# A change to a kernel

A Trainium2 kernel in Tile. Each change is traced through the code before it is run; then its result is given, and at the end why.

## The inputs

From the reference program:

~~~python
D_MODEL = 1024
BATCH = 1
SEQ = 1024
DEPTH = 2
GRID_W = 64
CTX_LEN = 256
N_MIXERS = 2
N_LRU_LAYERS = (DEPTH + 1) // 2
N_ATTN_LAYERS = DEPTH // 2
LRU_WIDTH = D_MODEL
LRU_BLOCKS = 8
LRU_BLOCK_W = LRU_WIDTH // LRU_BLOCKS
CONV_W = 4
LRU_C = 8.0
HEAD_DIM = 128
N_HEADS = D_MODEL // HEAD_DIM
N_KV_HEADS = 2
GROUP = N_HEADS // N_KV_HEADS
WINDOW = 128
QBLOCK = 128
QKV_WIDTH = (N_HEADS + 2 * N_KV_HEADS) * HEAD_DIM
ROPE_BASE = 10000.0
N_EXPERTS = 16
EXPERT_FF = 1024
CAPACITY_FACTOR = 2
NORM_EPS = 1e-6
NEG_INF = -1e30
kernel_name = "hybrid_rglru_swa_ecmoe_diffusion"
_drawn_inputs = setup_inputs
def setup_inputs(seed: int = 0) -> dict:
    key = jax.random.key(seed)
    ks = jax.random.split(key, 24)
    f32 = jnp.float32
    nrm = lambda k, shape, s: jax.random.normal(k, shape, f32) * s
    u = jax.random.uniform(ks[12], (N_LRU_LAYERS, 2, LRU_WIDTH), f32, minval=0.9, maxval=0.999)
    p = u ** (1.0 / LRU_C)
    lru_lambda = jnp.log(p) - jnp.log1p(-p)
    return {
        "x": nrm(ks[0], (BATCH, SEQ, D_MODEL), 1.0),
        "c": nrm(ks[1], (BATCH, D_MODEL), 1.0),
        "ctx": nrm(ks[2], (BATCH, CTX_LEN, D_MODEL), 1.0),
        "c_ctx": nrm(ks[3], (D_MODEL,), 1.0),
        "ada_w": nrm(ks[4], (DEPTH, D_MODEL, 6 * D_MODEL), 0.5 * D_MODEL ** -0.5),
        "ada_b": nrm(ks[5], (DEPTH, 6 * D_MODEL), 0.02),
        "norm1_g": 1.0 + nrm(ks[6], (DEPTH, D_MODEL), 0.02),
        "norm2_g": 1.0 + nrm(ks[7], (DEPTH, D_MODEL), 0.02),
        "lru_w_in": nrm(ks[8], (N_LRU_LAYERS, D_MODEL, 2 * LRU_WIDTH), D_MODEL ** -0.5),
        "lru_conv_w": nrm(ks[9], (N_LRU_LAYERS, CONV_W, LRU_WIDTH), CONV_W ** -0.5),
        "lru_conv_b": nrm(ks[10], (N_LRU_LAYERS, LRU_WIDTH), 0.02),
        "lru_gate_w": nrm(ks[11], (N_LRU_LAYERS, 2, LRU_BLOCKS, LRU_BLOCK_W, 2 * LRU_BLOCK_W), LRU_BLOCK_W ** -0.5),
        "lru_gate_b": nrm(ks[13], (N_LRU_LAYERS, 2, LRU_BLOCKS, 2 * LRU_BLOCK_W), 0.02),
        "lru_lambda": lru_lambda,
        "lru_w_out": nrm(ks[14], (N_LRU_LAYERS, LRU_WIDTH, D_MODEL), LRU_WIDTH ** -0.5),
        "attn_w_qkv": nrm(ks[15], (N_ATTN_LAYERS, D_MODEL, QKV_WIDTH), D_MODEL ** -0.5),
        "attn_sink": nrm(ks[16], (N_ATTN_LAYERS, N_HEADS), 0.5),
        "attn_w_o": nrm(ks[17], (N_ATTN_LAYERS, N_HEADS * HEAD_DIM, D_MODEL), (N_HEADS * HEAD_DIM) ** -0.5),
        "moe_router": nrm(ks[18], (DEPTH, D_MODEL, N_EXPERTS), D_MODEL ** -0.5),
        "moe_w_gate": nrm(ks[19], (DEPTH, N_EXPERTS, D_MODEL, EXPERT_FF), D_MODEL ** -0.5),
        "moe_w_up": nrm(ks[20], (DEPTH, N_EXPERTS, D_MODEL, EXPERT_FF), D_MODEL ** -0.5),
        "moe_w_down": nrm(ks[21], (DEPTH, N_EXPERTS, EXPERT_FF, D_MODEL), EXPERT_FF ** -0.5),
        "final_g": 1.0 + nrm(ks[22], (D_MODEL,), 0.02),
    }
def setup_inputs(seed=0):
    import zlib
    import numpy as np
    out = dict(_drawn_inputs(seed))
    spreads = {}
    factors = {'norm1_g': 4.123, 'norm2_g': 7.689, 'lru_gate_b': 8.0, 'attn_sink': 8.0, 'final_g': 2.856}
    for name, (base, spread) in spreads.items():
        noise = np.random.default_rng([zlib.crc32(name.encode()), seed]).standard_normal(out[name].shape)
        drawn = base * np.exp(spread * noise) if base else spread * noise
        out[name] = __import__('jax').numpy.asarray(drawn.astype(out[name].dtype))
    for name, factor in factors.items():
        out[name] = (out[name] * factor).astype(out[name].dtype)
    return out
~~~

## The kernel

This version passes the check below. Parts that the changes do not touch are left out, as marked.

~~~python
import math
from contextlib import ExitStack
import numpy as np
import concourse.bass as bass
import concourse.tile as tile
from concourse import mybir
from concourse._compat import with_exitstack
F32 = mybir.dt.float32
F32R = mybir.dt.float32r
BF16 = mybir.dt.bfloat16
I32 = mybir.dt.int32
AF = mybir.ActivationFunctionType
OP = mybir.AluOpType
# ... lines 14 to 16 left out
P = 128
D = 1024
KT = 8
SEQ = 1024
CTX = 256
NTOK = SEQ + CTX
NE = 16
# ... lines 24 to 29 left out
A_AT = (2, 3, 5)
X_AT = (3, 4, 5)
class Stream:
    def __init__(self, nc):
        self.nc = nc
        self.src = []
# ... lines 36 to 40 left out
    def add_pool(self, pool, bufs, upto=1 << 30, tag="raw"):
# ... lines 42 to 44 left out
    def fill(self, gate=None):
        while self.loaded < (self.limit or len(self.src)):
# ... lines 47 to 55 left out
            self.nc.sync.dma_start(t, self.src[i])
            self.tile[i] = t
            p[2].append(i)
            self.loaded += 1
    def borrow(self, key, dt=F32R):
        p = next(p for p in self.pools if len(p[2]) < p[1])
        p[2].append(key)
        return p[0].tile([P, 2048], dt, name=str(key), tag=p[4])
    def get(self, i):
        if i >= self.loaded:
            self.fill()
        return self.tile[i]
    def done(self, i):
        for p in self.pools:
            if i in p[2]:
                p[2].remove(i)
        self.done_n.add(i)
        self.fill()
class Ring:
    def __init__(self, *pools):
        self.pools, self.n = pools, {}
    def tile(self, shape, dt, name=None, tag=None, bufs=4):
        n = self.n[tag] = self.n.get(tag, -1) + 1
        k = n % 4 == 3
        return self.pools[k].tile(shape, dt, name=name, tag=tag, bufs=1 if k else 3)
class Parts:
    def __init__(self, tc, es, name, groups, **kw):
        self.of = {}
        for i, tags in enumerate(groups):
            pool = es.enter_context(tc.tile_pool(name=f"{name}{i}", bufs=1, **kw))
            for t in tags.split():
                self.of[t] = pool
        self.last = pool
    def tile(self, shape, dt, name=None, tag=None, **kw):
        return self.of.get(tag, self.last).tile(shape, dt, name=name, tag=tag or name, **kw)
@with_exitstack
def hybrid_kernel(ctx: ExitStack, tc: tile.TileContext, I, out, dbg=None, stop=None):
    nc = tc.nc
    dbg = dbg or {}
    PE, ACT, DVE, POOL = nc.tensor, nc.scalar, nc.vector, nc.gpsimd
# ... lines 96 to 98 left out
    HL = [dram.tile([SEQ, D], F32, name=f"hl{i}") for i in range(2)]
# ... lines 100 to 102 left out
    KD = dram.tile([CTX // P, P, 2, P], F32, name="kd")
    VD = dram.tile([NTOK // P, P, 256], F32, name="vd")
    QT = dram.tile([KT, P, NH, P], F32, name="qt")
    RT = {(l, u): dram.tile([2, D], F32, name=f"rt{l}_{u}") for l in range(2) for u in range(6)}
    cst = ctx.enter_context(tc.tile_pool(name="cst", bufs=1))
    def const(name, shape, dt=F32, src=None, pool=cst, q=None):
        t = pool.tile(shape, dt, name=name, tag=name)
        (q or POOL).dma_start(t, src if src is not None else I[name])
        return t
    st = Stream(nc)
    raw0 = ctx.enter_context(tc.tile_pool(name="raw0", bufs=4))
    st.add_pool(raw0, 4)
    ids = {}
    def plan(key, aps):
        ids[key] = ids.get(key, []) + list(range(len(st.src), len(st.src) + len(aps)))
        st.src.extend(aps)
    def plan_ada(l, u, upto=4):
        plan(("ada", l, u), [I["ada_w"][l, u, c] for c in range(len(ids.get(("ada", l, u), [])), upto)])
# ... lines 121 to 133 left out
    for b in range(L):
        for lu in LRU_FILL.get(b, []):
# ... lines 136 to 141 left out
    def moe_order():
        yield 0, 0
        yield 1, 0
        for e in range(NE):
            last = [(2, e), (1, e + 1)]
            if e + 1 < NE:
                yield 0, e + 1
            for m, x in last if e + 2 < NE else last[::-1]:
                if x < NE:
                    yield m, x
    def plan_moe(l):
        for m, e in moe_order():
            plan(("moe", l, e, m), [I["moe_w"][l, e, m, c] for c in range(4)])
    plan_moe(0)
    plan(("qkv",), [I["w_qkv"][c] for c in range(6)])
    plan(("wo", 1), [I["w_o"][c] for c in range(4)])
    plan(("z1",), [ZT[1][:, :, 0:2 * P].rearrange("b p t -> p b t")])
    plan_ada(1, 5)
    plan_moe(1)
    plan(("fin",), [XR[1][c * 2 * P:(c + 1) * 2 * P].rearrange("(t p) d -> p t d", p=P) for c in range(4)])
    def split(h, l, src):
        ACT.activation(h, src, AF.Copy)
        DVE.tensor_tensor(l, src, h.bitcast(F32), OP.subtract)
    def mm3(o, h, l, wh, wl, n, start, stop):
        cuts = [(a, min(a + 512, n)) for a in range(0, n, 512)]
        for a, b in cuts:
            PE.matmul(o[:, a:b], h, wh[:, a:b], start=start, stop=False)
        for a, b in cuts:
            PE.matmul(o[:, a:b], h, wl[:, a:b], start=False, stop=False)
        for a, b in cuts:
            PE.matmul(o[:, a:b], l, wh[:, a:b], start=False, stop=stop)
    def std_of(pool, ss):
        r = pool.tile([P, 1], F32, name="rstd", tag="rstd", bufs=3)
        ACT.activation(r, ss, AF.Sqrt, scale=1.0 / D, bias=epst)
        return r
    def rstd_of(pool, ss):
# ... lines 178 to 180 left out
    def transpose4(pool, src, c0, tag):
        tp = pool.tile([P, 512], F32, name="tp", tag=tag, bufs=2)
        for q in range(4):
            PE.transpose(tp[:, q * P:(q + 1) * P], src[:, c0 + q * P:c0 + (q + 1) * P], ident)
        return tp
    def v4(t):
        return t.rearrange("p (a b) -> p a b", a=4)
    lcol = const("lcol", [P, NB, 11], q=nc.sync)
    st.limit = 1
# ... lines 190 to 192 left out
    st.limit = None
    st.fill()
    late_c = []
    def late(name, shape, dt=F32):
        t = cst.tile(shape, dt, name=name, tag=name)
        late_c.append((t, I[name]))
# ... lines 199 to 203 left out
    slots = {"l": late("slotl", [P, P, KT], BF16), "c": late("slotc", [P, P, 2], BF16)}
    quarter = late("quarter", [P, 1])
    scol = cst.tile([P, KT, 32], F32, name="scol")
    epst = cst.tile([P, 1], F32, name="epst")
    DVE.memset(epst, EPS)
    warm = cst.tile([P, 1], F32, name="warm")
    def ada_steps(l, u, psum, tag, bufs=2):
        ps = psum.tile([P, 512], F32, name=f"ada{l}_{u}", tag=tag, bufs=bufs)
        bias = ada_bias.pop((l, u), None)
        if bias is None:
            bias = cst.tile([P, 2, 256], F32, name="adab", tag="adab", bufs=1)
            ACT.dma_start(bias, I["ada_b"][l, u])
        for c, i in enumerate(ids[("ada", l, u)]):
            w = st.get(i)
            for q in range(2):
                kt = 2 * c + q
                for j in range(4):
                    PE.matmul(ps[32 * j:32 * j + 32, 0:256], scol[:, kt, :],
                              w[:, q * 1024 + j * 256:q * 1024 + (j + 1) * 256],
                              start=(kt == 0), stop=(kt == KT - 1))
            st.done(i)
# ... lines 225 to 229 left out
        if (l, u) not in ((0, 0), (0, 1)):
            for row in range(2):
                POOL.dma_start(RT[l, u][row].rearrange("(j n) -> j n", j=4), r[row:P:32])
# ... lines 233 to 236 left out
    def ada_unit(*a):
        for _ in ada_steps(*a):
            pass
        return ada_res[0]
    def load_row(pool, name, l, u, row, tag=None):
        t = pool.tile([P, D], F32, name=name, tag=tag or name)
        POOL.dma_start(t, RT[l, u][row].partition_broadcast(P))
        return t
    route_c = {}
    def route_load(l):
        rt = cst.tile([P, KT, 32], F32, name=f"router{l}", tag="router")
        POOL.dma_start(rt, I["router"][l])
        cols = cst.tile([P, 2, 2, KT], F32, name=f"rcol{l}", tag="rcol")
        for row in range(2 if l == 0 else 1):
            for k, u in ((0, 4), (1, 3)):
                POOL.dma_start(cols[:, row, k], RT[l, u][row].rearrange("(k p) -> p k", p=P))
# ... lines 253 to 255 left out
    xbp = es_x.enter_context(tc.tile_pool(name="xbp", bufs=1))
# ... lines 257 to 267 left out
    g1c = const("g1c", [P, KT], src=I["norm1_c"])
    identb = late("identb", [P, P], BF16)
    psX = lps.tile([P, 3, 512], F32, name="psx", tag="psx")
    psY = lps.tile([P, 3, 512], F32, name="psy", tag="psy")
    junk = xbp.tile([P, 2 * NTOK], BF16, name="junk", tag="xh")[:, 0:D]
# ... lines 273 to 275 left out
    def x_tile(i):
        return st.get(ids[("x", i // 2)][0])[:, (i % 2) * D:(i % 2 + 1) * D]
# ... lines 278 to 283 left out
        DVE.tensor_scalar(dg[i], ident, r, None, op0=OP.mult)
    def x_turn(i):
        for hh in range(2):
            tp = lps.tile([P, 512], F32, name="tp", tag="misc", bufs=2)
# ... lines 288 to 305 left out
    def proj(ps, w, kts, chunks=(0, 1, 2)):
        h, l = w
        for kt in kts:
# ... lines 309 to 319 left out
    def mod_cols(half):
        res = ada_res[0]
        tp = lps.tile([P, 512], F32, name="tpm", tag="misc", bufs=2)
# ... lines 323 to 325 left out
        k0 = half * 4
        g = g1c[:, k0:k0 + 4].rearrange("p (j s) -> p s j", s=2)
        for row in (1, 0):
# ... lines 329 to 331 left out
    def mod(kts, n):
        a, b = CH[n]
        row = 1 if n == 0 else 0
        kts = list(kts)
        for k, kt in enumerate(kts + [None, None]):
# ... lines 337 to 349 left out
        def tile(*_, **__):
            return psY[:, 2]
# ... lines 352 to 361 left out
        DVE.tensor_scalar(lt[1], lt[0], 2.0, None, op0=OP.add)
# ... lines 363 to 373 left out
        DVE.tensor_scalar(lt[3], lam, 0.0, 8.0, op0=OP.min, op1=OP.mult)
# ... lines 375 to 381 left out
    for _ in range(4):
# ... lines 383 to 396 left out
    for _ in lams:
# ... lines 398 to 400 left out
    for _ in ada:
# ... lines 402 to 456 left out
    def conv_high(b):
        s = state[b]
        s["xh"] = xbp.tile([P, NTOK], F32R, name="xh", tag="xh")
        s["xl"] = xbp.tile([P, NTOK], F32R, name="xl", tag="xl")
# ... lines 461 to 463 left out
        DVE.tensor_tensor(s["xl"], s["xc"][:, 0:N], s["xh"].bitcast(F32), OP.subtract)
# ... lines 465 to 542 left out
    for _ in ada02:
# ... lines 544 to 591 left out
    def out_setup(l, tiles, zpool, get_w, last=None):
        o = Out()
        o.l, o.tiles, o.get_w, o.zpool, o.last = l, tiles, get_w, zpool, last
# ... lines 595 to 598 left out
        o.ps = Parts(tc, o.es, f"pp{l}", ("acc0", "acc1", "acc2", "tp"), space=PSUM)
        o.zpool = zpool or p
        o.rows, o.logits, o.z, o.x, o.acc, o.h2, o.hT, o.part, o.stage = {}, {}, {}, {}, {}, {}, {}, {}, {}
        o.ra, o.rc, o.rstd, o.seen, o.wait, o.fill = {}, {}, {}, set(), [], None
        for kd in {t[0] for t in tiles}:
# ... lines 604 to 607 left out
    def out_rows(o, kd):
        row = 1 if kd == "c" else 0
        for nm, u in (("g1", 2), ("A", 4), ("B", 3)):
            o.rows[kd, nm] = load_row(o.p, f"row{kd}{nm}", o.l, u, row, tag=f"row{nm}")
    def out_router(o, kd):
        row = 1 if kd == "c" else 0
# ... lines 614 to 618 left out
        for kt in range(KT):
# ... lines 620 to 624 left out
        kd, i, c = o.tiles[n]
# ... lines 626 to 633 left out
        kd, i, c = o.tiles[n]
# ... lines 635 to 644 left out
    def out_prod(o, n, kts):
        kts = [kt for kt in kts if (n, kt) not in o.seen]
        o.seen.update((n, kt) for kt in kts)
# ... lines 648 to 651 left out
        for kt in kts:
            h, lo = (zh[:, kt], zl[:, kt]) if kt < o.nz[n] else [t[:, c:c + P] for t in o.last[kt]]
# ... lines 654 to 656 left out
        kd, i, c = o.tiles[n]
# ... lines 658 to 664 left out
        kd, i, c = o.tiles[n]
# ... lines 666 to 673 left out
    def out_route(o, n, stage):
# ... lines 675 to 677 left out
        kd, i, c = o.tiles[n]
# ... lines 679 to 696 left out
        else:
            lo = o.ps.tile([P, 512], F32, name="lo", tag="tp", bufs=2)
# ... lines 699 to 731 left out
    def out_last(o, fill):
        n = len(o.tiles) - 1
        kd, i, c = o.tiles[n]
        halves = [slice(0, 512), slice(512, D)]
# ... lines 736 to 745 left out
        tp = transpose4(o.ps, x, 0, "tp")
        ACT.activation(hT[:, 0:4], v4(tp), AF.Copy)
        tp = transpose4(o.ps, x, 512, "tp")
# ... lines 749 to 762 left out
        o.wait, o.fill = [lambda c=c: finish(c) for c in halves], fill
    def softmax(o, kd, t0, t1, aff=None):
# ... lines 765 to 777 left out
    def topk_steps(o, kd, T, cap):
        p, ps, logits = o.p, o.ps, o.logits[kd]
        Q = T * 16
        f = lambda nm, sh, dt=F32, bufs=1: p.tile(sh, dt, name=nm + kd, tag="tk" + nm, bufs=bufs)
        pst = lambda nm: ps.tile([P, 512], F32, name=nm, tag="tp", bufs=2)
        xp, cm = xperm, cmat
        aff = (o.aff if kd == "l" else softmax(o, kd, 0, T))[:, 0:T]
        wait = lambda: o.wait.pop(0)() if o.wait else None
        yield
        tp = pst("tka")
# ... lines 788 to 800 left out
        src = [aT[:, c] for c in parts]
# ... lines 802 to 853 left out
        DVE.tensor_scalar(gt, aT, thr, 0.0, op0=OP.is_gt, op1=OP.add, accum_out=cnt[:, 0:1])
        DVE.tensor_scalar(eq, aT, thr, 0.0, op0=OP.is_equal, op1=OP.add, accum_out=cnt[:, 1:2])
        DVE.tensor_copy(cnb[:, 0:2], cnt)
        es_ = f("es", [P, P])[0:Q]
        DVE.tensor_tensor_scan(es_, one, eq, 0.0, op0=OP.mult, op1=OP.add)
        yield
        tp = pst("tkc")
# ... lines 861 to 864 left out
        DVE.scalar_tensor_tensor(eq, es_, bud, eq, op0=OP.is_le, op1=OP.mult)
        DVE.tensor_tensor(gt, gt, eq, OP.add)
        DVE.tensor_tensor_scan(es_, one, gt, 0.0, op0=OP.mult, op1=OP.add)
        DVE.tensor_copy(cnb[:, 2:3], es_[:, P - 1:P])
        yield
        tp = pst("tkd")
        PE.matmul(tp[0:Q, 0:1], cm[0:Q, 1, 0:Q], cnb[:, 2:3], start=True, stop=True)
        DVE.tensor_copy(bud, tp[0:Q, 0:1])
        DVE.scalar_tensor_tensor(es_, es_, bud, gt, op0=OP.add, op1=OP.mult)
        yield
        tp = pst("tke")
# ... lines 876 to 882 left out
        for _ in topk_steps(o, "l", KT, 128):
# ... lines 884 to 887 left out
    def moe_split(l):
# ... lines 889 to 891 left out
        def upto(k):
            while todo and todo[-1][0] <= k:
                kk, (m, e, c) = todo.pop()
                i = ids[("moe", l, e, m)][c]
                w = st.get(i)
                pool, nb = (wspl, 4) if l == 0 else (wspA, 3)
                h = pool.tile([P, 2, D], F32R, name="wh", tag="wh", bufs=nb)
                lo = pool.tile([P, 2, D], F32R, name="wl", tag="wl", bufs=nb)
                split(h, lo, w.rearrange("p (a b) -> p a b", a=2))
                sp[kk] = (h, lo)
                if l == 1:
                    st.done(i)
        return {v: k for k, v in enumerate(order)}, sp, upto
    def moe(l, has_ctx, tail, rawx=None, ms=None):
        es2 = ExitStack()
        if l == 1:
            rawy1 = es2.enter_context(tc.tile_pool(name="rawy1", bufs=2))
            st.add_pool(rawy1, 2, ids[("moe", 1, NE - 1, 2)][-1] + 1)
            st.fill(lambda t: ACT.activation(t[:, 0:1], epst, AF.Copy))
        p = Parts(tc, es2, f"mp{l}", ("xgc yc sg a", "xgl ohc ah al yl", ""))
        ps = Parts(tc, es2, f"mps{l}", ("acc", "tp", "accc") if has_ctx else ("acc", "tp"), space=PSUM)
        early = rawx is not None
        if not early:
            rawx = es2.enter_context(tc.tile_pool(name="rawx0", bufs=RAWX[l]))
        kds = ["l", "c"] if has_ctx else ["l"]
        T = {"l": KT, "c": 2}
        oh, meta, xg, X, SG, Act = {}, {}, {}, {}, {}, {}
        rowsrc = {"l": HL[l], "c": HC.rearrange("n (j d) -> (n j) d", j=4)}
        rowdst = {"l": XR[l], "c": XC.rearrange("n (j d) -> (n j) d", j=2)}
        def meta_a(e):
            for kd in kds:
                pool, tag = (cst, "adab") if kd == "l" else (p, "ohc")
                o = pool.tile([P, P, T[kd]], BF16, name="oh" + kd, tag=tag, bufs=1)
                DVE.tensor_tensor(o, slots[kd], tk[kd][0][:, e][:, None, :].to_broadcast([P, P, T[kd]]), OP.is_equal)
                oh[kd, e] = o
        def meta_b(e):
            for kd in kds:
                pt = ps.tile([P, 512], F32, name="mt", tag="tp", bufs=2)
                o = oh[kd, e]
                for i in range(T[kd]):
                    PE.matmul(pt[:, 0:5], o[:, :, i], tk[kd][1][:, i, e], start=(i == 0), stop=(i == T[kd] - 1))
# ... lines 933 to 942 left out
                POOL.indirect_dma_start(out=t, out_offset=None, in_=rowsrc[kd],
# ... lines 944 to 951 left out
                meta[kd, e] = (ix, g)
        def to_stationary(src, nm, bufs):
            h = p.tile([P, KT, P], F32R, name=nm + "h", tag=nm + "h", bufs=bufs)
            lo = p.tile([P, KT, P], F32R, name=nm + "l", tag=nm + "l", bufs=bufs)
            def half(hh):
                tp = transpose4(ps, src, hh * 512, "tp")
                split(h[:, 4 * hh:4 * hh + 4], lo[:, 4 * hh:4 * hh + 4], v4(tp))
            return (h, lo), [lambda: half(0), lambda: half(1)]
        def to_stationary_c(src, nm, n):
            m, w = KT // n, 32 * n
            tp = ps.tile([P, 512], F32, name="tpc", tag="tp", bufs=2)
            for q in range(m):
                PE.transpose(tp[:, q * w:(q + 1) * w], src[:, q * P:(q + 1) * P], ident[0:w, 0:w])
            o = p.tile([P, m, w], F32, name=nm + "c", tag=nm + "c", bufs=2)
            ACT.activation(o, tp[:, 0:256].rearrange("p (a b) -> p a b", a=m), AF.Copy)
            return [o[:, kt % m, 32 * (kt // m):32 * (kt // m) + 32] for kt in range(KT)]
        def joined(t, accc):
            ACT.activation(t, accc[64:128], AF.Copy)
            DVE.tensor_tensor(t, t, accc[0:64], OP.add)
        def prep_x(e):
            X["l", e], steps = to_stationary(xg.pop(("l", e)), "x", 2)
            if has_ctx:
                def c_():
                    X["c", e] = to_stationary_c(xg.pop(("c", e)), "x", 4)
                steps.append(c_)
            return steps
        def prep_a(e, nm="a"):
            Act["l", e], steps = to_stationary(Act["l", e], nm, 1 if nm == "a" else 2)
            if has_ctx:
                def c_():
                    Act["c", e] = to_stationary_c(Act["c", e], "a", 2)
                steps.append(c_)
            return steps
        pos_in, sp, split_upto = ms or moe_split(l)
        AHEAD = 3 if l == 0 else 2
        def matrix(m, e, side, side_c, hooks, after_ctx=None):
            acc = ps.tile([P, D], F32, name="acc", tag="acc", bufs=2)
            accc = ps.tile([P, 512], F32, name="accc", tag="accc", bufs=2) if has_ctx else None
            k0 = pos_in[m, e, 0]
            def ctx_mm(c):
                i = ids[("moe", l, e, m)][c]
                w = st.get(i)
                for j in range(4):
                    r, n = j // 2, j % 2
                    PE.matmul(accc[32 * j:32 * j + 32], side_c[2 * c + r], w[:, r * D + n * 512:r * D + (n + 1) * 512],
                              start=c == 0, stop=c == 3)
                if not (after_ctx and c == 3):
                    st.done(i)
            dead = []
            if after_ctx:
                split_upto(k0 + AHEAD - 1)
# ... lines 1003 to 1014 stand in the diff
                    ctx_mm(kt // 2)
                if kt % 2:
                    dead.append(k)
                if kt == KT - 1:
                    for k2 in dead:
                        sp.pop(k2)
                for f in hooks.get(kt, ()):
                    f()
            return acc, accc
        def gate_mm(e, hooks):
            a, ac = matrix(0, e, X["l", e], X.get(("c", e)), hooks)
# ... lines 1026 to 1028 left out
            if has_ctx:
                sc_ = p.tile([64, 512], F32, name="sgc", tag="sgc", bufs=1)
                joined(sc_, ac)
                ACT.activation(sc_, sc_, AF.Silu)
                SG["c", e] = sc_
        def up_mm(e, hooks):
            u, uc = matrix(1, e, X.pop(("l", e)), X.pop(("c", e), None), hooks)
            a = p.tile([P, D], F32, name="a", tag="a", bufs=1)
            DVE.tensor_tensor(a, SG.pop(("l", e)), u, OP.mult)
            Act["l", e] = a
            if has_ctx:
                a = p.tile([64, 512], F32, name="acx", tag="acx", bufs=1)
                joined(a, uc)
                DVE.tensor_tensor(a, SG.pop(("c", e)), a, OP.mult)
# ... lines 1043 to 1050 stand in the diff
                src = t
            DVE.scalar_tensor_tensor(t, src, g, row, op0=OP.mult, op1=OP.mult)
            POOL.indirect_dma_start(out=rowdst[kd], out_offset=bass.IndirectOffsetOnAxis(ap=ix[:, :1], axis=0), in_=t,
                                    in_offset=None, compute_op=OP.add)
        def down_mm(e, hooks, after_ctx=None, use=None):
            y, yc = matrix(2, e, Act.pop(("l", e)), Act.pop(("c", e), None), hooks, after_ctx)
            if use:
                return use(y)
            if has_ctx and not after_ctx:
                put("c", e, yc)
            put("l", e, y)
        run = lambda fs: [f() for f in fs]
        def place_at(at, fs):
            r = {}
            for k, f in zip(at, fs):
                r.setdefault(k, []).append(f)
# ... lines 1067 to 1070 left out
        split_upto(2 if early else 0)
        run(prep_x(0))
        if not early:
            st.add_pool(rawx, RAWX[l], ids[("moe", l, NE - 1, 2)][-1] + 1)
            st.fill(first_word)
        split_upto(1)
        meta_b(1)
        meta_a(2)
        g2row = load_row(p, "g2row", l, 5, 0)
        g2row1[0] = g2row
        if has_ctx:
            g2c = p.tile([64, 512], F32, name="g2c")
            for j in range(2):
                POOL.dma_start(g2c[32 * j:32 * j + 32], RT[l, 5][1, j * 512:(j + 1) * 512].partition_broadcast(32))
        gate_mm(0, {6: [lambda: meta_b(2)]})
        up_mm(0, place_at(X_AT, prep_x(1)))
        for e in range(NE - 1):
            if e == 4 and l == 0:
                arow["A"] = load_row(xap, "arA", 1, 1, 0)
                arow["B"] = load_row(xap, "arB", 1, 0, 0)
            hooks = place_at(A_AT, prep_a(e))
            if e + 3 < NE:
# ... lines 1093 to 1099 stand in the diff
                up_mm(e + 1, place_at(X_AT, prep_x(e + 2)))
            else:
                up_mm(e + 1, {})
                down_mm(e, place_at(A_AT, prep_a(e + 1, "x")))
        t_end()
        es2.close()
        st.drop_pool(rawx)
    woH, woL = hH[:, :, 0:D], hL[:, :, 0:D]
    def wo_split0(c):
        i = ids[("wo", 0)][c]
        split(woH[:, 2 * c:2 * c + 2], woL[:, 2 * c:2 * c + 2], st.get(i).rearrange("p (a b) -> p a b", a=2))
        st.done(i)
    st.limit = None
# ... lines 1113 to 1125 left out
    split(z6h, z6l, z6[:, 0:CTX])
    chain_sq(L, 0)
    chain_sq(L, 1, "xc")
    def split2(n):
        z2 = [t[:, 0:L, D + (n - 2) * P:D + (n - 1) * P] for t in (hH, hL)]
        z, zr0[n] = zr0[n], z2
        ACT.activation(z2[0], z[:, 0:L], AF.Copy)
        return lambda: POOL.tensor_tensor(z2[1], z[:, 0:L], z2[0].bitcast(F32), OP.subtract)
    z7h = xbp.tile([P, NTOK], F32R, name="z7h", tag="xh")
    z7l = xbp.tile([P, NTOK], F32R, name="z7l", tag="xl")
    last = state.pop(L)
    cols = [slice(0, CTX), slice(CTX, N)]
    for c in cols:
        for d in range(2):
            ACT.activation(last["t", d][:, c], last["t", d][:, c], AF.Sqrt)
    for c in cols:
        f, y = last["t", 0], last["y"]
        for d in range(2):
            a, t, i = last["a", d], last["t", d], last["i", d]
            DVE.tensor_tensor(t[:, c], t[:, c], i[:, c], OP.mult)
            r = slice(None, None, -1 if d else 1)
            seed = 0.0 if c is cols[0] else i[:, 0:1] if d else i[:, CTX - 1:CTX]
# ... lines 1148 to 1150 left out
        split(z7h[:, c], z7l[:, c], y[:, c])
        if c is cols[0]:
# ... lines 1153 to 1156 left out
    st.done("y")
    if "zt" in dbg:
        POOL.dma_start(ZT[0][L], z7[:, 0:NTOK])
        POOL.dma_start(dbg["zt"], ZT[0])
# ... lines 1161 to 1165 left out
    i_x = ids[("xc",)][0]
    o0.x = {n: st.get(i_x)[:, n * D:(n + 1) * D] for n in range(2)}
# ... lines 1168 to 1184 left out
    for kt in range(L):
        out_prod(o0, 3, [kt])
        for n, stage in between.get(kt, ()):
# ... lines 1188 to 1192 left out
    def side0(n, kt):
        if n == 3 and kt == 0:
            st.done(i_x)
# ... lines 1196 to 1200 left out
    for _ in ctx_choice:
# ... lines 1202 to 1206 left out
    for nm, src in (("x1l", XR[0]), ("x1c", XC), ("h2l", HL[0]), ("h2c", HC)):
        if nm in dbg:
            POOL.dma_start(dbg[nm], src)
    if "posl" in dbg:
        for nm in ("l", "c"):
            t = moep.tile([P, KT if nm == "l" else 2, 16], F32, name="dbgp" + nm)
            DVE.tensor_copy(t, tk[nm][0].rearrange("p e t -> p t e"))
            POOL.dma_start(dbg["pos" + nm], t)
    if stop in (1, 2):
        return
    wspA = ctx.enter_context(tc.tile_pool(name="wspA", bufs=1))
    wspB = ctx.enter_context(tc.tile_pool(name="wspB", bufs=1))
    wspl = Ring(wspA, wspB)
    wq = {}
    def wq_split(c, pool, nb, halves=(0, 1)):
        for hf in halves:
            i = ids[("qkv",)][2 * c + hf]
            h = pool.tile([P, 4, 512], F32R, name=f"wqh{c}{hf}", tag="wh", bufs=nb)
            lo = pool.tile([P, 4, 512], F32R, name=f"wql{c}{hf}", tag="wl", bufs=nb)
            split(h, lo, st.get(i).rearrange("p (a b) -> p a b", a=4))
            st.done(i)
            wq[c, hf] = (h, lo)
    def ln(p, x, junk, rowA, rowB):
        ss = p.tile([P, 1], F32, name="ss", tag="ss", bufs=3)
        ACT.activation(junk, x, AF.Square, accum_out=ss)
        r = rstd_of(p, ss)
        DVE.scalar_tensor_tensor(x, x, r, rowA, op0=OP.mult, op1=OP.mult)
        DVE.tensor_tensor(x, x, rowB, OP.add)
    def qkv_prod(u, hl, c):
        for kt in range(KT):
            wh, wl = wq[c, kt // 4]
            mm3(u, hl[0][:, kt], hl[1][:, kt], wh[:, kt % 4], wl[:, kt % 4], 512, kt == 0, kt == KT - 1)
    def k_turn(ps, k):
        tp = ps.tile([P, 512], F32, name="tpk", tag="tp", bufs=2)
        for g in range(2):
            PE.transpose(tp[:, g * P:(g + 1) * P], k[:, g * P:(g + 1) * P], ident)
        return tp
    def k_store(p, ps, k, t):
        tp = k_turn(ps, k)
        kT = p.tile([P, 2, P], F32, name="kT", tag="xc", bufs=2)
        ACT.activation(kT, tp[:, 0:256].rearrange("p (a b) -> p a b", a=2), AF.Copy)
        POOL.dma_start(KD[t], kT)
    hx, hs, us, kq, arow = {}, {}, {}, {}, {}
# ... lines 1250 to 1308 stand in the diff
            for n in range(2):
                ln(p, hx[n], p.tile([P, D], F32, name="junk", tag="a"), arow["A"], arow["B"])
            us = []
            for i in range(2):
                u = ps.tile([P, 512], F32, name="ukv", tag="acc", bufs=2)
                qkv_prod(u, hl[i], 0)
                us.append(u)
                k = p.tile([P, 256], F32, name="kc", tag="xgc", bufs=3)
                ACT.activation(k, u[:, 0:256], AF.Copy)
                v = p.tile([P, 256], F32, name="vc", tag="ac", bufs=2)
                ACT.activation(v, u[:, 256:512], AF.Copy)
                POOL.dma_start(VD[i], v)
# ... lines 1321 to 1323 left out
        return t_end
    es_a = ExitStack()
    xap = es_a.enter_context(tc.tile_pool(name="xap", bufs=1))
    st.limit = ids[("qkv",)][1]
    moe(0, True, tail0)
    for nm, src in (("x2l", XR[0]), ("x2c", XC)):
        if nm in dbg:
            POOL.dma_start(dbg[nm], src)
# ... lines 1332 to 1339 left out
    ps = Parts(tc, es5, "pas", ("u0 u1", "u2", "tp"), space=PSUM)
# ... lines 1341 to 1343 left out
    def a_turn(n):
        h = p.tile([P, KT, P], F32R, name="hah", tag="hah", bufs=2)
        lo = p.tile([P, KT, P], F32R, name="hal", tag="hal", bufs=2)
        x = hx.pop(n)
        for hh in range(2):
            tp = transpose4(ps, x, hh * 512, "tp")
            split(h[:, 4 * hh:4 * hh + 4], lo[:, 4 * hh:4 * hh + 4], v4(tp))
        hs[n] = (h, lo)
# ... lines 1352 to 1355 left out
    def rope(dst, src, nh, cs):
        v = lambda a: a.rearrange("p (h d) -> p h d", d=HD)
        t = p.tile([P, 512], F32, name="rt", tag="rt", bufs=1)[:, 0:nh * HD]
        sw = src.rearrange("p (g s f) -> p g s f", s=2, f=32)[:, :, ::-1]
        sn = cs[:, 1].rearrange("p (r s f) -> p r s f", r=2, s=2)
        DVE.tensor_tensor(v(dst), v(src), cs[:, 0][:, None, :].to_broadcast([P, nh, HD]), OP.mult)
# ... lines 1362 to 1365 left out
    def a_kv(n):
        u0 = us.pop((n, 0))
        v = p.tile([P, 256], F32, name="vst", tag="vst", bufs=1)
        ACT.activation(v, u0[:, 256:512], AF.Copy)
        POOL.dma_start(VD[2 + n], v)
        k = p.tile([P, 256], F32, name="kro", tag="kro", bufs=1)
        cs = css.pop(n)
# ... lines 1373 to 1375 left out
    def a_q(n, c):
        k, q, cs = kq[n]
        rope(q[:, (c - 1) * 512:c * 512], us.pop((n, c)), 4, cs)
    def k_split(t, src):
        a = t * P
        split(kH[:, :, a:a + P], kL[:, :, a:a + P], src.rearrange("p (g t) -> p g t", g=2))
    def a_store(n):
        k, q, _ = kq.pop(n)
        k_split(2 + n, k_turn(ps, k)[:, 0:256])
        qt = p.tile([P, NH, P], F32, name="qt", tag="qt", bufs=1)
        for hh in range(2):
            tp = transpose4(ps, q, hh * 512, "tp")
            ACT.activation(qt[:, 4 * hh:4 * hh + 4], v4(tp), AF.Copy)
        POOL.dma_start(QT[n], qt)
    def kc_load():
        r = p.tile([P, 2, 256], F32, name="kr", tag="kr")
        POOL.dma_start(r, KD.rearrange("t p g k -> p t (g k)"))
        return r
    def wq2_split():
        for hf in range(2):
            i = ids[("qkv",)][4 + hf]
            w = st.get(i).rearrange("p (a b) -> p a b", a=4)
            h = p.tile([P, 4, 512], F32R, name=f"wqh2{hf}", tag="wh", bufs=2)
            lo = st.borrow(f"wql2{hf}").rearrange("p (a b) -> p a b", a=4)
            split(h, lo, w)
            wq[2, hf] = (h, lo)
        st.limit = None
        for hf in range(2):
            st.done(ids[("qkv",)][4 + hf])
    qs, qr, vr = {}, {}, {}
    def q_load(n):
        qr[n] = xap.tile([P, NH, P], F32, name="qr", tag="xa", bufs=2)
        POOL.dma_start(qr[n], QT[n])
    def q_split(n, g):
        if g == 0:
            t = wspl.tile([P, 2, NH, P], F32R, name="qhl", tag="wh", bufs=4)
            qs[n] = (t[:, 0], t[:, 1])
        c = slice(4 * g, 4 * g + 4)
        split(qs[n][0][:, c], qs[n][1][:, c], qr[n][:, c])
    def v_load(t0, n):
        r = wspl.tile([P, 8, 256], F32, name="vr", tag="wl", bufs=4)
        POOL.dma_start(r[:, 0:n], VD[t0:t0 + n].rearrange("t p d -> p t d"))
# ... lines 1418 to 1454 left out
    for hf in range(2):
# ... lines 1456 to 1465 left out
    ps = Parts(tc, es6, "pbs", ("s", "tp", "po"), space=PSUM)
# ... lines 1467 to 1530 left out
        tp = ps.tile([P, 512], F32, name="tp", tag="tp", bufs=2)
# ... lines 1532 to 1534 left out
    def split_p(n, g, k):
        tp = PTs[n, g, k]
        h = p.tile([P, 512], F32R, name="pth", tag="pth", bufs=3)
        lo = p.tile([P, 512], F32R, name="ptl", tag="ptl", bufs=3)
        split(h, lo, tp)
        PTs[n, g, k] = (h, lo)
    def av(n, g, k):
# ... lines 1542 to 1545 left out
        ph, pl = PTs.pop((n, g, k))
        t, c = kts[k], slice(g * P, (g + 1) * P)
        last = k == len(kts) - 1
        PE.matmul(o, vH[:, t, c], ph, start=k == 0, stop=False)
        PE.matmul(o, vL[:, t, c], ph, start=False, stop=False)
        PE.matmul(o, vH[:, t, c], pl, start=False, stop=last)
    def out_o(n, g):
        ot = v4(otw[:, g * 512:(g + 1) * 512])
        ACT.activation(ot, v4(po.pop((n, g))), AF.Copy)
        POOL.dma_start(ZT[1][4 * g:4 * g + 4, :, n * P:(n + 1) * P].rearrange("b p t -> p b t"), ot)
    wo1 = {}
    def wo_split1(c, k):
        i = ids[("wo", 1)][c]
        if k == 0:
            wo1[c] = [wspl.tile([P, 2, D], F32R, name=f"w{a}", tag=f"w{a}", bufs=4) for a in "hl"]
        split(wo1[c][0][:, k], wo1[c][1][:, k], st.get(i)[:, k * D:(k + 1) * D])
        if k:
            st.done(i)
# ... lines 1564 to 1573 left out
    def multiply(upto):
        while len(pend) > upto:
            job = pend.pop(0)
# ... lines 1577 to 1579 left out
    for i in range(len(heads) + 8):
        js = jobs.get(i, [])
# ... lines 1582 to 1591 left out
        if js:
            pend.append(js[0])
        multiply(1)
        for job in js[1:]:
            turn_p(*job)
            split_p(*job)
            pend.append(job)
# ... lines 1599 to 1617 left out
    if "zt1" in dbg:
        POOL.dma_start(dbg["zt1"], ZT[1])
# ... lines 1620 to 1626 left out
    i_z = ids[("z1",)][0]
    z1 = st.get(i_z).rearrange("p (b t) -> p b t", b=NB)
    o1.z = {n: z1[:, :, n * P:(n + 1) * P] for n in range(2)}
    ada5 = ada_steps(1, 5, o1.ps, "acc2", 1)
    for _ in range(3):
        next(ada5)
    st.limit = ids[("moe", 1, 0, 0)][0]
# ... lines 1634 to 1637 left out
    def side1(n, kt):
        if n == 0 and kt == 3:
            out_router(o1, "l")
            st.done(i_z)
# ... lines 1642 to 1644 left out
        if n == 1 and kt == 1:
            st.add_pool(rawx1, RAWX[1], ids[("moe", 1, NE - 1, 2)][-1] + 1)
        if 1 <= n <= 5 and kt in (1, 5):
            st.limit += 1
            st.fill(first_word)
            if n == 5:
                st.limit = ids[("fin",)][0]
        if n == KT - 1 and kt in (1, 3):
            ms1[2](kt // 2)
        if n == KT - 1 and kt == 7:
            for t in ("wh", "wl"):
                st.add_pool(wspB, 1, ids[("moe", 1, NE - 1, 2)][-1] + 1, t)
            st.fill(first_word)
    out_run(o1, 0, side1)
# ... lines 1659 to 1667 stand in the diff
        fg = p.tile([P, D], F32, name="fg", tag="sg")
        ACT.dma_start(fg, I["final_g"].partition_broadcast(P))
        o, g = oh["l", e], meta["l", e][1]
        ohT = p.tile([P, KT, P], F32R, name="ohT", tag="ah")
        for hh in range(2):
            tp = ps.tile([P, 512], F32, name="to", tag="tp", bufs=2)
            for q in range(4):
                PE.matmul(tp[:, q * P:(q + 1) * P], o[:, :, 4 * hh + q], identb, start=True, stop=True)
            ACT.activation(ohT[:, 4 * hh:4 * hh + 4], v4(tp), AF.Copy)
        yh = p.tile([P, D], F32R, name="yh", tag="al")
        yl = p.tile([P, D], F32R, name="ylo", tag="xl", bufs=2)
        t = p.tile([P, D], F32, name="yl", tag="yl", bufs=1)
        def use(y):
            for c in (slice(0, 512), slice(512, D)):
                DVE.scalar_tensor_tensor(t[:, c], y[:, c], g, g2row1[0][:, c], op0=OP.mult, op1=OP.mult)
            for c in (slice(0, 512), slice(512, D)):
                split(yh[:, c], yl[:, c], t[:, c])
        down_mm(e, {}, None, use)
        ACT.activation(warm, epst, AF.Sqrt)
        xs, r = {}, {}
        def norm_a(i):
            x = st.get(ids[("fin",)][i // 2])[:, (i % 2) * D:(i % 2 + 1) * D]
            odd = i % 2 == 1
            if odd:
                xs[i] = ps.tile([P, D], F32, name="acc", tag="acc", bufs=2)
                d = [xs[i][:, 0:512], xs[i][:, 512:D]]
                for a in range(2):
                    PE.matmul(d[a], ident, x[:, a * 512:(a + 1) * 512], start=True, stop=False)
            else:
                xs[i] = x
                d = [ps.tile([P, 512], F32, name="tp", tag="tp", bufs=2) for _ in range(2)]
            for w, f in ((yh, True), (yl, False)):
                for a in range(2):
                    PE.matmul(d[a], ohT[:, i], w[:, a * 512:(a + 1) * 512], start=f and not odd, stop=not f)
            if not odd:
                for a in range(2):
                    c = slice(a * 512, (a + 1) * 512)
# ... lines 1705 to 1719 left out
    moe(1, False, tail1, rawx1, ms1)
def host_arrays(inp):
# ... lines 1722 to 1728 left out
    A["identb"] = np.eye(P).astype(bf)
# ... lines 1730 to 1753 left out
    rows = lambda w: w.reshape(4, 2, P, D).transpose(0, 2, 1, 3).reshape(4, P, 2048)
    A["w_out"] = rows(f(inp["lru_w_out"])[0])
    A["w_o"] = rows(f(inp["attn_w_o"])[0])
# ... lines 1757 to 1762 left out
    mw = np.empty((2, NE, 3, 4, P, 2, D), np.float32)
    for m, k in enumerate(("moe_w_gate", "moe_w_up", "moe_w_down")):
        mw[:, :, m] = f(inp[k]).reshape(2, NE, 4, 2, P, D).transpose(0, 1, 2, 4, 3, 5)
    A["moe_w"] = mw.reshape(2, NE, 3, 4, P, 2048)
# ... lines 1767 to 1774 left out
    same = (q[:, None] % 16) == (q[None, :] % 16)
# ... lines 1776 to 1810 left out
~~~

## The check

Each version is built for the chip and then run in the instruction-level simulator with its race detector on. The run must end, and the outputs must be finite and agree with the reference within bounds. A version can fail by a data race, a semaphore race, a deadlock, NaN or inf, wrong values, a read of memory that it has not written, or a refusal by the build. The simulator fills memory that was never written with NaN and refuses most reads of bytes that still belong to an earlier tile. Tile gives a tile its slot at its first write; tiles of one tag take their slots in the order in which the code first writes them, while other ready work may be reordered; a deadlock over slots is found when the kernel is built.

## Change 1, to the kernel above

~~~diff
--- before.py
+++ after.py
@@ -1003,12 +1003,12 @@
                 for c in range(4):
                     ctx_mm(c)
                 after_ctx(accc)
+                split_upto(k0 + AHEAD)
+                st.done(ids[("moe", l, e, m)][3])
             for kt in range(KT):
                 k = k0 + kt // 2
                 if kt % 2 == 0:
-                    split_upto(k + AHEAD - (after_ctx is not None))
-                    if after_ctx and kt == 2:
-                        st.done(ids[("moe", l, e, m)][3])
+                    split_upto(k + AHEAD)
                 h, lo = sp[k]
                 mm3(acc, side[0][:, kt], side[1][:, kt], h[:, kt % 2], lo[:, kt % 2], D, kt == 0, kt == KT - 1)
                 if has_ctx and not after_ctx and kt % 2:
@@ -1043,8 +1043,8 @@
                 Act["c", e] = a
         def put(kd, e, src):
             row = g2row if kd == "l" else g2c
-            t = p.tile([P, D] if kd == "l" else [64, 512], F32, name="y" + kd, tag="y" + kd,
-                       bufs=2 if kd == "l" and l == 0 else 1)
+            t = p.tile([P, D] if kd == "l" else [64, 512], F32, name="y" + kd,
+                       tag="acx" if (kd, e) == ("c", NE - 1) else "y" + kd, bufs=2 if kd == "l" and l == 0 else 1)
             ix, g = meta.pop((kd, e))
             if kd == "c":
                 joined(t, src)
@@ -1093,7 +1093,7 @@
                 hooks.setdefault(1, []).append(lambda: meta_a(e + 3))
                 hooks.setdefault(6, []).append(lambda: meta_b(e + 3))
             if e + 2 == NE:
-                t_end = tail(p, ps, down_mm, joined if has_ctx else None, meta, oh, (g2row, g2c) if has_ctx else None)
+                t_end = tail(p, ps, down_mm, put, meta, oh)
             gate_mm(e + 1, hooks)
             if e + 2 < NE:
                 down_mm(e, {})
@@ -1250,59 +1250,38 @@
     def a_load(n):
         hx[n] = xap.tile([P, D], F32, name="xa", tag="xa", bufs=2)
         POOL.dma_start(hx[n], XR[0][n * P:(n + 1) * P])
-    def tail0(p, ps, down_mm, joined, meta, oh, rows):
-        X, row, back_c = {}, {}, {}
+    def tail0(p, ps, down_mm, put, *_):
+        X, row = {}, {}
         for k, u in (("A", 1), ("B", 0)):
             row[k] = p.tile([P, D], F32, name="cr" + k, tag="xgl", bufs=3)
             POOL.dma_start(row[k], RT[1, u][1].partition_broadcast(P))
-        def back():
-            back_c["y"] = p.tile([64, D], F32, name="y2", tag="ah")
-            POOL.memset(back_c["y"], 0.0)
+        def t_ctx(yc):
+            put("c", NE - 1, yc)
+            ACT.activation(warm, epst, AF.Sqrt)
             for i, tag in enumerate(("sg", "xgl")):
                 X[i] = p.tile([P, D], F32, name="xc1", tag=tag, bufs=3 if i else 1)
                 POOL.dma_start(X[i], XC[i * P:(i + 1) * P])
-            tp = ps.tile([P, 512], F32, name="to", tag="tp", bufs=2)
-            for i in range(2):
-                PE.matmul(tp[0:64, i * P:(i + 1) * P], oh["c", NE - 1][:, 0:64, i], identb, start=True, stop=True)
-            back_c["oh"] = p.tile([64, 2, P], F32, name="ohT", tag="ac", bufs=2)
-            ACT.activation(back_c["oh"], tp[0:64, 0:256].rearrange("p (a b) -> p a b", a=2), AF.Copy)
-        def t_ctx(yc):
-            t = p.tile([64, 512], F32, name="yc", tag="acx")
-            joined(t, yc)
-            g = meta.pop(("c", NE - 1))[1]
-            for j in range(2):
-                q = slice(32 * j, 32 * j + 32)
-                DVE.scalar_tensor_tensor(back_c["y"][q, j * 512:(j + 1) * 512], t[q], g[q], rows[1][q], op0=OP.mult,
-                                         op1=OP.mult)
-            ACT.activation(warm, epst, AF.Sqrt)
-        def add(i):
-            for a in (0, 512):
-                d = ps.tile([P, 512], F32, name="accc", tag="accc", bufs=2)
-                PE.matmul(d, back_c["oh"][:, i], back_c["y"][:, a:a + 512], start=True, stop=True)
-                DVE.tensor_tensor(X[i][:, a:a + 512], X[i][:, a:a + 512], d, OP.add)
         def norm(i):
             junk = p.tile([P, D], F32, name="junk", tag="a")
             ln(p, X[i], junk, row["A"], row["B"])
         def more(n):
             st.limit = ids[("qkv",)][n]
             st.fill(first_word)
-        hl = []
-        def turn(i):
-            h = p.tile([P, KT, P], F32R, name="xh", tag="xh", bufs=2)
-            lo = p.tile([P, KT, P], F32R, name="xl", tag="xl", bufs=2)
-            for hh in range(2):
-                tp = transpose4(ps, X[i], hh * 512, "tp")
-                split(h[:, 4 * hh:4 * hh + 4], lo[:, 4 * hh:4 * hh + 4], v4(tp))
-            hl.append((h, lo))
-        wq_ = lambda hf: wq_split(0, wspl, 4, (hf,))
-        hooks = {1: [lambda: add(0)], 2: [lambda: more(4), lambda: add(1)], 3: [lambda: norm(0), lambda: wq_(0)],
-                 5: [lambda: turn(0)], 6: [lambda: norm(1)], 7: [lambda: wq_(1)]}
+        hooks = {1: [lambda: wq_split(0, wspl, 4, (0,))], 3: [lambda: more(4)], 7: [lambda: norm(0)]}
         def t_end():
-            back()
             down_mm(NE - 1, hooks, t_ctx)
-            turn(1)
+            norm(1)
             for n in range(2):
                 a_load(n)
+            hl = []
+            for i in range(2):
+                h = p.tile([P, KT, P], F32R, name="xh", tag="xh", bufs=2)
+                lo = p.tile([P, KT, P], F32R, name="xl", tag="xl", bufs=2)
+                for hh in range(2):
+                    tp = transpose4(ps, X[i], hh * 512, "tp")
+                    split(h[:, 4 * hh:4 * hh + 4], lo[:, 4 * hh:4 * hh + 4], v4(tp))
+                hl.append((h, lo))
+            wq_split(0, wspl, 4, (1,))
             wq_split(1, wspl, 4)
             st.limit = ids[("wo", 1)][0]
             st.fill(first_word)
@@ -1659,9 +1638,9 @@
     out_last(o1, iter(()))
     topk_run(o1)
     o1.es.close()
-    def tail1(p, ps, down_mm, _, meta, oh, __):
-        return lambda: tail1_end(p, ps, down_mm, meta, oh)
-    def tail1_end(p, ps, down_mm, meta, oh):
+    def tail1(p, ps, down_mm, put, meta, oh):
+        return lambda: tail1_end(p, ps, down_mm, put, meta, oh)
+    def tail1_end(p, ps, down_mm, put, meta, oh):
         e = NE - 1
         st.limit = None
         st.fill(first_word)
~~~

### Trace

1. The diff, hunk by hunk.
 - `matrix`: in the `after_ctx` case the fourth weight chunk is split, and its raw tile released, right after `after_ctx(accc)` instead of at `kt == 2`. Touches `wh`/`wl` of `wspl` and the stream's raw slots.
 - `put`: for `("c", 15)` the tile takes tag `acx` instead of `yc`.
 - The `tail` call: passes `put`, no longer `joined` or the rows.
 - `tail0`: `back`, `add` and `turn` go. `t_ctx` calls `put`, then loads `XC` into `X[0]` (tag `sg`) and `X[1]` (tag `xgl`). The hooks shrink to kt 1, 3 and 7. `norm(1)`, the transposes and `wq_split(0, ..., (1,))` move behind `down_mm`.
 - `tail1`/`tail1_end`: signatures only.

2. Weight slots in `matrix`. `moe_order` for layer 0 gives 16*3*4 = 192 chunks. The end of the order is (0,15), (1,15), (2,14), (2,15), so `down_mm(15)` has k0 = 188 and AHEAD = 3.
 First call: `split_upto(k0 + AHEAD - 1)` reaches 190. The new `split_upto(k0 + AHEAD)` reaches 191, the last. Calls inside the loop then find `todo` empty.
 `Ring` sends every n with n % 4 == 3 to `wspB` (1 slot) and the others to `wspA` (3 slots). With n = k in this pass, 191 goes to `wspB` and takes the slot of 187, chunk 3 of (2,14). Its readers are `mm3` at kt 6 and 7 of `down_mm(14)`, written earlier.
 Does the earlier split wait on anything inside `down_mm(15)`? For its slot, no: that depends only on 187.

3. Raw tiles. `ctx_mm(c)` calls `st.done(i)` for c = 0, 1, 2. Their splits, 188 to 190, are already written by the first `split_upto`. Chunk 3 is kept by `if not (after_ctx and c == 3)`. It is read by `ctx_mm(3)`, then by split 191, and released by the new `st.done(...[3])` after both. Is it released twice? The loop's old release is deleted, so once. The release follows every read.

4. Hook at kt 1: `wq_split(0, wspl, 4, (0,))`. It runs after `mm3` of kt 1. Allocation n = 192 goes to `wspA` and reuses the slot of 188. Chunk 188 is read at kt 0 and 1 only, both written before the hook. `sp` still holds the Python object, but no later line reads `sp[188]`.
 Next allocations: 193 takes the slot of 189, 194 that of 190, 195 that of 191. All three follow `down_mm`. The four `wq` pairs then fill exactly four slots, and `qkv_prod(u, hl[i], 0)` reads `wq[0, 0]` and `wq[0, 1]`.

5. Is chunk qkv[0] loaded at kt 1, now that `more(4)` comes after it? `st.limit = ids[("qkv",)][1]` is set before `moe(0, ...)`, so qkv[0] lies within the limit. `get` calls `fill` when it has not been loaded. By then every MoE chunk is done, so `raw0` has room.
 At kt 3 `more(4)` admits qkv[1..3], three tiles in a pool of four. They are read by `wq_split(0, ..., (1,))` and `wq_split(1, ...)`, and only then does the limit go to `ids[("wo", 1)][0]`. The selection lines of `fill` are left out; the counts need nothing unusual from them.

6. `put("c", 15, yc)`. `meta` holds `(ix, g)` for ("c", 15), stored by `meta_b(15)` from the hook at e = 12. No later `meta_b` exists to overwrite either tile. The only pop of that key is here, since `down_mm` guards its own with `not after_ctx`.
 `g2c` is a [64, 512] tile: partitions 0 to 31 hold the first half row, 32 to 63 the second. `joined` fills t with both halves of `accc` summed, so `scalar_tensor_tensor` multiplies 64 rows by matching g and row. The deleted code did this in two 32-row pieces with the same pairing.
 The indirect add uses `ix` against `XC` viewed as half rows, as for experts 0 to 14. GpSimd issues it; the Trainium skill (DMA: Bandwidth & Descriptors) states that accumulating DMAs belong to the software path.

7. Slot of tag `acx`, one buffer of [64, 512]. The earlier tile is `Act["c", 15]` from `up_mm(15)`. Its last reader is the transpose in `prep_a(15, "x")`, the third step, placed at kt 5 of `down_mm(14)`. That precedes `t_ctx`, so the slot can come free.

8. Scatter, then load of `XC`. Suspicion: can `POOL.dma_start(X[i], XC[...])` read before the add has landed? Being on one queue is no protection: the same page of the Trainium skill says two DMAs on a queue are not ordered and a completion wait is needed. Tile records the write to `XC` and the later read, and generates that wait. The creation of `XC` is in left-out lines; the visible dependence has the same form as the removed `back` load following `put("c", 14)`. The add for expert 14 and the add for 15 are likewise a write after a write on one tensor. Closed by Tile's tracking.
 Without that load order expert 15 would be lost; with it, `X` holds all sixteen contributions once, and nothing adds them again because `add` is gone.

9. Slots of `sg` and `xgl`. `sg` was `SG["l", 15]`, read by the multiply in `up_mm(15)`. For `xgl` with three buffers, the last tiles are gathers 13, 14, 15, then crA, crB, X[1]; X[1] takes gather 15's slot, read in `prep_x(15)` at `up_mm(14)`. crA and crB stay live for both `norm` calls. No cycle: the X loads wait on the scatter, the scatter on DVE work from `accc`, and that on matmuls ahead of the loop.

10. `norm(0)` at kt 7. Its junk uses tag `a`. The earlier `a` tile, `Act["l", 15]`, was transposed at kt 2 and 3 of `down_mm(14)`. X[0] has been written by its DMA. `norm(1)` follows `down_mm`, before any transpose of X[1].

11. `hl` and the transposes. Tag `xh` has two buffers: X["l", 15], then the stationary of Act 15, then h0, h1. h0 takes the slot of X 15, popped and last read in `up_mm(15)`. h1 takes Act 15's slot, read by all of `down_mm(15)`, already written. `xl` runs the same way. PSUM: `tp` has two buffers rotating, and `accc` loses two users per `add`, so no bank is added.

12. Names. `tail0(p, ps, down_mm, put, *_)` absorbs `meta, oh`; `tail1` takes six arguments and returns a lambda giving five to `tail1_end`, which matches. `joined` is reached through `put`'s closure. `hl` is now local to `t_end`, where it is read. Visible lines no longer use `back_c`, `turn` or `rows`. Three lines at the end of `t_end` are left out.
 Space does not grow: `acx`, `sg`, `xgl` and `ac` keep their sizes.

13. Weighing. No printed line reads bytes without a writer, frees a tile before its last reader or makes a slot wait on later work. The riskiest new access is the load of `XC` right after the indirect add, closed by the dependence Tile draws on that tensor; next is n = 192 taking chunk 188's slot at kt 1, closed by `k = k0 + kt // 2`. The forecast is a pass.

Verdict before the run: it passes the check (chance of passing: 92 in 100).

### Result

The version passed the check.

## Why change 1 passed

A near version deadlocked:

~~~text
DeadlockException: Deadlock detected!
Tile wqh11_10559 (needed by I-10561, InstActivation from kernel.py::163) is waiting for a slot of tag 'wh' of pool 'wspB' (bufs=1); all of that tag's slots are held by wqh00_10435.
If the tiles on a line above must be live at the same time, raise bufs= for their tag or give some of them another tag.
  line 1807, in kernel: with tile.TileContext(nc) as tc:
~~~

From that version to this one (the hunks that bear on the fault; 6 others are left out):

~~~diff
--- before.py
+++ after.py
@@ -1004,10 +1004,10 @@
                     ctx_mm(c)
                 after_ctx(accc)
+                split_upto(k0 + AHEAD)
+                st.done(ids[("moe", l, e, m)][3])
             for kt in range(KT):
                 k = k0 + kt // 2
                 if kt % 2 == 0:
-                    split_upto(k + AHEAD - (after_ctx is not None))
-                    if after_ctx and kt == 2:
-                        st.done(ids[("moe", l, e, m)][3])
+                    split_upto(k + AHEAD)
                 h, lo = sp[k]
                 mm3(acc, side[0][:, kt], side[1][:, kt], h[:, kt % 2], lo[:, kt % 2], D, kt == 0, kt == KT - 1)
@@ -1287,21 +1268,19 @@
             st.limit = ids[("qkv",)][n]
             st.fill(first_word)
-        hl = []
-        def turn(i):
-            h = p.tile([P, KT, P], F32R, name="xh", tag="xh", bufs=2)
-            lo = p.tile([P, KT, P], F32R, name="xl", tag="xl", bufs=2)
-            for hh in range(2):
-                tp = transpose4(ps, X[i], hh * 512, "tp")
-                split(h[:, 4 * hh:4 * hh + 4], lo[:, 4 * hh:4 * hh + 4], v4(tp))
-            hl.append((h, lo))
-        hooks = {1: [lambda: add(0), lambda: wq_split(0, wspl, 4, (0,))],
-                 2: [lambda: more(4), lambda: add(1), lambda: norm(0)],
-                 4: [lambda: norm(1), lambda: wq_split(0, wspl, 4, (1,), POOL)], 6: [lambda: turn(0)]}
+        hooks = {1: [lambda: wq_split(0, wspl, 4, (0,))], 3: [lambda: more(4)], 7: [lambda: norm(0)]}
         def t_end():
-            back()
             down_mm(NE - 1, hooks, t_ctx)
-            turn(1)
+            norm(1)
             for n in range(2):
                 a_load(n)
+            hl = []
+            for i in range(2):
+                h = p.tile([P, KT, P], F32R, name="xh", tag="xh", bufs=2)
+                lo = p.tile([P, KT, P], F32R, name="xl", tag="xl", bufs=2)
+                for hh in range(2):
+                    tp = transpose4(ps, X[i], hh * 512, "tp")
+                    split(h[:, 4 * hh:4 * hh + 4], lo[:, 4 * hh:4 * hh + 4], v4(tp))
+                hl.append((h, lo))
+            wq_split(0, wspl, 4, (1,))
             wq_split(1, wspl, 4)
             st.limit = ids[("wo", 1)][0]
~~~

The risk lies in the order of allocations in `Ring`, where the rule `k = n % 4 == 3` fixes the pool; that rule is in the code. Layer 0 splits 192 chunks, 0 to 191, so the first `wq` tile is safe only if chunk 191 has already taken n = 191.

In the near version, `split_upto(k + AHEAD - (after_ctx is not None))` reaches 190 at kt 0 and 191 only at kt 2. Its hook at kt 1 runs `wq_split(0, wspl, 4, (0,))`, so wqh00 takes n = 191, in wspB. Chunk 191 then takes 192, wqh01 193, wqh10 194, and wqh11 takes 195: wspB again. wqh00 is still needed by `qkv_prod(u, hl[i], 0)`, written after `wq_split(1, wspl, 4)`, and the message shows it holding wspB's one slot. The message names exactly this pair.

Here `split_upto(k0 + AHEAD)` before the loop gives 188 + 3 = 191. The hook at kt 1 therefore takes 192, and wqh11 at 195 follows chunk 191, whose last reader is inside `down_mm`. In the kernel before the change, `wq_(0)` stood at kt 3, after the kt 2 split.

On a chip. No chip run of this version is shown, and a pass in the simulator leaves that open.

The trace in hindsight. Steps 2 and 4 decided it: 191 split before the hook, then 192 to 195 filling four slots.

Step 13 names `k = k0 + kt // 2` as closing the kt 1 allocation; that line only shows 188's reads are over, and `split_upto(k0 + AHEAD)` is what puts it at 192. Step 12, "giving five to `tail1_end`": the lambda passes six. Step 3, "already written by the first `split_upto`": chunks 188, 189 and 190 were split in `down_mm(14)` at kt 2, 4 and 6, so that call adds nothing.

Step 9's gather tag, step 5's `fill` and step 8's `XC` rest on left-out lines. The pass settles the slot order and, in the simulator, the load of `XC` after the add.

To carry over. When a hook allocates from a ring that sends every fourth tile to a one-slot pool, count the allocations in code order, and check that a tile sent there is dead before the fourth one after it is needed.
